# A change to a kernel

A Trainium2 kernel in raw Bass. Each change is traced through the code before it is run; then its result is given, and at the end why.

## The inputs

From the reference program:

~~~python
D_MODEL = 1024
BATCH = 1
SEQ = 512
DEPTH = 2
MEM_LEN = 256
Q_BLOCK = 128
NSA_Q_BLOCK = 32
N_BUCKETS = 32
MAX_DISTANCE = 128
RMS_EPS = 1e-6
ROPE_THETA = 10000.0
NEG_INF = -1e30
D_FF = 2816
A_HEADS = 8
A_KV = 2
A_GRP = A_HEADS // A_KV
A_DH = 64
CMP_LEN = 32
CMP_STRIDE = 16
SLC_LEN = 64
SLC_TOP = 16
WIN = 512
FORCE_BONUS = 1e3
B_HEADS = 8
B_DH = 64
IDX_HEADS = 8
IDX_DH = 32
IDX_TOPK_MAX = 256
C_HEADS = 8
C_Q_RANK = 256
C_KV_RANK = 128
C_DN = 64
C_DR = 32
C_DV = 64
D_HEADS = 4
D_DH = 64
D_DV = 128
X_HEADS = 4
X_DH = 128
N_BIAS_HEADS = A_HEADS + B_HEADS + D_HEADS
EV_SIZES = (A_HEADS * A_DH, 6 * A_KV * A_DH, 3 * A_HEADS,
            B_HEADS * B_DH, B_DH, B_DH, IDX_HEADS * IDX_DH, IDX_DH, IDX_HEADS)
EV_IN = sum(EV_SIZES)
EV_OUT = A_HEADS * A_DH + B_HEADS * B_DH
OD_SIZES = (C_Q_RANK, C_KV_RANK, C_DR, D_HEADS * 2 * D_DH, D_HEADS * 2 * D_DH, D_HEADS * D_DV)
OD_IN = sum(OD_SIZES)
OD_OUT = C_HEADS * C_DV + D_HEADS * D_DV
~~~

The reference program's inputs, by name, type and shape:

~~~text
x: float32 [1, 512, 1024]
mem: float32 [1, 256, 1024]
rel_bias_table: float32 [32, 20]
norm_pre: float32 [2, 4, 1024]
norm_post: float32 [2, 4, 1024]
mem_norm: float32 [2, 1024]
ffn_wg: float32 [2, 2, 1024, 2816]
ffn_wu: float32 [2, 2, 1024, 2816]
ffn_wd: float32 [2, 2, 2816, 1024]
ev_w_in: float32 [1, 1024, 2240]
ev_cmp_pe: float32 [1, 2, 32, 64]
ev_cmp_w: float32 [1, 2, 32, 64, 64]
ev_w_out: float32 [1, 1024, 1024]
od_w_in: float32 [1, 1024, 1952]
od_q_norm: float32 [1, 256]
od_kv_norm: float32 [1, 128]
od_w_uq: float32 [1, 256, 768]
od_w_ukv: float32 [1, 128, 1024]
od_lambda: float32 [1, 4, 64]
od_subln: float32 [1, 128]
od_w_out: float32 [1, 1024, 1024]
xa_wq: float32 [2, 1024, 512]
xa_wkv: float32 [2, 1024, 1024]
xa_wo: float32 [2, 512, 1024]
~~~

## The kernel

This version passes the check below. Parts that the changes do not touch are left out, as marked.

~~~python
import math
import numpy as np
import concourse.bass as bass
from concourse import mybir
F32, F32R, BF16, I32 = mybir.dt.float32, mybir.dt.float32r, mybir.dt.bfloat16, mybir.dt.int32
ACT, ALU = mybir.ActivationFunctionType, mybir.AluOpType
P = 128
D, T, MEM, DFF, DEPTH = 1024, 512, 256, 2816, 2
KC = D // P
NT = T // P
MT = MEM // P
FC = DFF // P
BUCKETS, MAX_DIST = 32, 128
A_HEADS, B_HEADS, C_HEADS, D_HEADS, X_HEADS = 8, 8, 8, 4, 4
BIAS_HEADS = A_HEADS + B_HEADS + D_HEADS
DH, IDX_HEADS, IDX_DH, TOPK = 64, 8, 32, 128
# ... lines 17 to 19 left out
DN, DR, DV = 64, 32, 128
# ... lines 21 to 24 left out
LINE = T + P - 1
# ... lines 26 to 29 left out
HALF = (slice(0, T // 2), slice(T // 2, T))
LAG = (0, 0, 2, 5)
FIRST_LAG = (0, 3, 5, 7)
FIRST_SUMS, FIRST_TURN = 9, 11
HALVED = {1: (7,), 3: (4, 5, 6, 7), 4: (7,), 5: (7,), 7: (4, 5, 6, 7), 8: (7,)}
# ... lines 35 to 41 stand in the diff
IQ, IK, VG, KB, QB, KCMP, VCMP, KS, VS, KW, VW, QA = 0, 2, 3, 4, 5, 9, 10, 11, 12, 13, 14, 15
CQ, CKV, KR, DQ, DK, DVT = 0, 2, 3, 4, 8, 12
# ... lines 44 to 49 left out
def plan():
# ... lines 51 to 69 left out
    add("uq", 2, C_HEADS)
# ... lines 71 to 74 left out
    return units, chunks, u
def attention_jobs():
# ... lines 77 to 88 stand in the diff
    UNIT, CHUNK, N_UNITS = plan()
    JOBS = attention_jobs()
    JOB0 = [sum(len(j) for j in JOBS[:n]) for n in range(len(JOBS))]
    base = -(-nc.sbuf_base // LINE_BYTES) * LINE_BYTES
    class Region:
        def __init__(self, at):
            self.at = at
        def put(self, name, shape, dt):
            size = int(np.prod(shape[1:])) * (2 if dt == BF16 else 4)
            t = nc.alloc_sbuf_tensor_at(name, shape, dt, offset=self.at)
# ... lines 99 to 106 stand in the diff
    w_hi = [keep.put(f"w_hi{j}", [P, KC * P], F32R) for j in range(R)]
    w_lo = [keep.put(f"w_lo{j}", [P, KC * P], F32R) for j in range(R)]
    at_h = keep.at
    h_hi = keep.put("h_hi", [P, KC, T], F32R)
    h_lo = keep.put("h_lo", [P, KC, T], F32R)
    y_ffn = Region(at_h).put("y_ffn", [P, KC, T], F32)
    r_sb = keep.put("r_tok", [P, T], F32)
    sq = [keep.put(f"sq{j}", [P, T], F32) for j in range(2)]
    sq_sum = keep.put("sq_sum", [P, T], F32)
    step = [keep.put(f"step{j}", [P, T], F32) for j in range(2)]
# ... lines 117 to 133 left out
    def attention_buffers(m, tag):
        return ([m.put(f"{tag}_logit{j}", [P, T], F32) for j in range(N_LOGIT)],
                [m.put(f"{tag}_prob{j}", [P, T], F32) for j in range(N_PROB)],
                [m.put(f"{tag}_probT{j}", [P, T], F32) for j in range(N_PROBT)])
# ... lines 138 to 145 stand in the diff
    cmp_prob = m.put("cmp_prob", [P, 2, NT, 2 * GC], F32)
    at = m.at
    ev_bufs = attention_buffers(m, "ev")
    n = Region(at)
    cmp_w = n.put("cmp_w", [P, 2, CMP_LEN // 2, DH], F32)
    cmp_x = n.put("cmp_x", [P, 2, CMP_LEN // 2, 2, N_CMP], F32)
    vcT = n.put("v_cmpT", [DH, 2, N_CMP], F32)
    ev_causal = n.put("ev_causal", [P, T], F32)
    taken_mask = m.put("sel_mask", [P, NT - 1, T], BF16)
    ev_strip = [m.put(f"ev_strip{j}", [P, T], F32) for j in range(4)]
# ... lines 156 to 177 left out
    od_causal = n.put("od_causal", [P, T], F32)
# ... lines 179 to 185 left out
    mla_v = n.put("mla_v", [P, NT, T], F32)
# ... lines 187 to 206 left out
    lines_dram = nc.dram_tensor("bias_lines", [BIAS_HEADS, LINE + 1], F32, kind="Internal").ap()
    line_rows = nc.dram_tensor("bias_line_rows", [BIAS_HEADS, P, LINE + 1], F32, kind="Internal").ap()
    bank = [nc.alloc_psum_tensor(f"bank{b}", [P, 512], F32) for b in range(8)]
    B_STAT, B_RT = 4, 5
    B_T, B_O = (6, 7), (3, 4)
# ... lines 212 to 216 left out
    def bank_of(name, c, half=0):
        kind = name.rstrip("0123")
        if kind in ("up", "ev_in", "od_in") and c == R:
# ... lines 220 to 227 left out
        half, c = divmod(i, KC)
# ... lines 229 to 237 left out
    def sem(name):
        sems.setdefault(name, nc.alloc_semaphore(name))
        return sems[name]
# ... lines 241 to 262 left out
    hi_done = sem("hi_done")
    lo_done = sem("lo_done")
    dve_done = sem("dve_done")
    turned = sem("turned")
    rows_done = sem("rows_done")
# ... lines 268 to 271 left out
    k_lo_pool = sem("k_lo_pool")
# ... lines 273 to 279 left out
    probT_copied = sem("probT_copied")
    pv_done = sem("pv_done")
    coef_done = sem("coef_done")
    scaled = sem("scaled")
    idx_done = sem("idx_done")
    relu_done = sem("relu_done")
# ... lines 286 to 292 stand in the diff
    mla_chunk = sem("mla_chunk")
    v_made = sem("v_made")
# ... lines 295 to 315 left out
    for kind, k in [("pre", 0), ("post", 1), ("pre", 1), ("mem", 0), ("post", 2), ("pre", 2), ("post", 3), ("pre", 3),
# ... lines 317 to 326 left out
        n_cp += kind in ("pre", "mem")
    ADD, n_add = {}, 0
    for kind, k in [("post", 1), ("mem", 0), ("post", 2), ("post", 3), ("post", 4), ("post", 5), ("mem", 1), ("post", 6),
                    ("post", 7), ("post", 8)]:
        ADD[kind, k] = n_add
        n_add += 7 if kind == "mem" else HALVED.get(k, (7,))[0] - 1
# ... lines 333 to 336 left out
    LAST0 = {s: sum(1 for k in range(1, s) if k in HALVED) for s in range(9)}
# ... lines 338 to 344 stand in the diff
    TURN, n_turn = {}, 1
    for name, k in [("vg", 1), ("ev_v", 2), ("xv0", 4), ("dv", 4), ("xv1", 4)]:
        TURN[name] = n_turn
        n_turn += k
    V_ROWS = {"vg": 2, "ev_v": 3, "xv0": 10, "dv": 14, "xv1": 18}
    ev_heads = [h for f in range(A_HEADS // 2) for h in (f, f + 4)] + list(range(A_HEADS, A_HEADS + B_HEADS))
    STRIPS = {0: (ev_heads, ev_strip, [sem(f"ev_strip_in{j}") for j in range(4)], 2),
              2: (list(range(A_HEADS + B_HEADS, BIAS_HEADS)), od_strip, [sem(f"od_strip_in{j}") for j in range(3)], 1)}
    EV_POS = {h: k for k, h in enumerate(ev_heads)}
    def kind_of(job):
        phase, (kind, h, i) = job
        w = P * (i + 1)
# ... lines 357 to 368 stand in the diff
            g, k = h // 4, EV_POS[h]
# ... lines 370 to 384 stand in the diff
                     v=[dv[:, h, j, :] for j in range(i + 1)], parts=[(0, w, od_strip[h % 3][:, off:off + w], None)],
# ... lines 386 to 393 stand in the diff
                     out=(h, slice(0, P), q), strip=None)
# ... lines 395 to 397 left out
    OUT_KEY = ["ev_o", "xo0", None, "od_o", "xo1"]
    SUB_AT = 5
    BUFS = [ev_bufs, x_bufs, od_bufs, od_bufs, x_bufs]
    INFO = [[kind_of((p, job)) for job in jobs] for p, jobs in enumerate(JOBS)]
    n_turns = 0
    for infos in INFO:
        for n, info in enumerate(infos):
            info["turn"] = n_turns
            n_turns += info["turns"]
# ... lines 407 to 418 stand in the diff
        n_fill += count
# ... lines 420 to 424 left out
    def dv_bank(h):
        return B_T[(INFO[2][DV_STEP[h] - TURN_AT]["turn"] + 1) % 2 if h else TURN["dv"] % 2]
    def probs_of(phase, s):
        kind, f, i = JOBS[phase][s]
        return cmp_prob[:, f % 2, i, :] if kind == "cmp" else BUFS[phase][1][s % N_PROB]
# ... lines 430 to 444 left out
    def q_head(g):
        chunk, e = q_chunk(g), DH * (g % 2)
        other = DH - e
        return ev[e:e + DH, chunk, :], q_st[g % 4][e:e + DH, :], q_st[g % 4][other:other + DH, :]
    with nc.Block() as block:
        @block.sync
        def _(sp):
            def load(j, src, cols):
                sp.dma_start(raw[j][:, 0:cols], src).then_inc(raw_loaded[j], 16)
# ... lines 454 to 509 left out
        def _(pool):
# ... lines 511 to 535 left out
            def pre_norm(s):
                for c in range(1, KC):
                    pool.wait_ge(sq_done, SQ["pre", s]["sq"] + c + 1)
# ... lines 539 to 541 left out
            def pre_norm_halves(s):
                n = PRE_ADD[s]
                for half, last in enumerate((KC - 1, POOL_LAST)):
                    total = sq_sum[:, HALF[half]]
                    for c in range(1, last + 1):
                        pool.wait_ge(sq_done, SQ["pre", s]["sq"] + KC * half + c + 1)
# ... lines 548 to 566 left out
            def q_parts(k0, k1):
                if k0 == 0:
                    pool.wait_ge(relu_done, (NT - 1) * IDX_HEADS)
                    pool.wait_ge(rows_done, V_ROWS["vg"] + 1)
                for k in range(k0, k1):
                    src, hi, lo = q_head(k)
                    if k == 3:
                        pool.wait_ge(mask_done, 1)
                    if k >= 4:
                        last = max(n for n, info in enumerate(INFO[0]) if info["strip"] == k - 4 and info["k_lo"] is not None)
                        pool.wait_ge(qk_done, last + 1)
                    pool.wait_ge(chunk_out, CHUNK["ev_in"] + q_chunk(k) + 1)
                    pool.tensor_scalar(hi, src, 1.0, 0.0, ALU.mult, ALU.add).then_inc(q_hi_done, 1)
                    pool.wait_ge(q_hi_done, k + 1)
                    pool.tensor_tensor(lo, src, hi.bitcast(F32), ALU.subtract).then_inc(q_lo_done, 1)
                    pool.wait_ge(q_lo_done, k + 1)
            def cmp_tokens(n):
# ... lines 584 to 587 left out
                e = slice(DH * g, DH * g + DH)
                proj = ev[e, (KCMP, VCMP)[kv], :]
                blocks = bass.AP(proj.tensor, proj.offset + odd,
                                 [list(proj.ap[0]), [2, CMP_LEN // 2], [CMP_STRIDE, N_CMP]])
                pe_ = cmp_pe[e, kv, odd:CMP_LEN:2].unsqueeze(2).to_broadcast([DH, CMP_LEN // 2, N_CMP])
# ... lines 593 to 605 stand in the diff
                pool.wait_ge(k_lo_pool, 9)
# ... lines 607 to 623 left out
            for n in range(2):
                if n == 1:
# ... lines 626 to 632 left out
                    for k in range(4):
                        rows = slice(DR * k, DR * k + DR)
# ... lines 635 to 643 left out
        def _(pe):
# ... lines 645 to 677 left out
            def half_sums(s, half):
                key, first = ("post", s), HALVED[s][0]
                pe.wait_ge(sq_added, ADD[key] + first - 1)
                pe.wait_ge(sq_done, SQ[key]["sq"] + first + (half + 1) * len(HALVED[s]) - half)
# ... lines 682 to 765 left out
            def first_pre_norm():
                for t in range(KC + FIRST_LAG[-1]):
                    for k in range(R):
# ... lines 769 to 771 left out
                        if k == 0:
                            pe.wait_ge(hi_done, c + 1)
                            pe.wait_ge(lo_done, c + 1)
# ... lines 775 to 785 left out
                pe.wait_ge(rows_done, 2)
# ... lines 787 to 826 left out
            def turn_rows(key, k, src, tiles, to=None):
                n = TURN[key] + k
                to = B_T[n % 2] if to is None else to
                for i in range(tiles):
                    mm = pe.transpose(bank[to][:, P * i:P * i + P], src[:, P * i:P * i + P], ident[:])
                mm.then_inc(turned, 1)
            def attention(phase, hooks={}):
                infos, j0 = INFO[phase], JOB0[phase]
                probTs = BUFS[phase][2]
                n = len(infos)
                def logit(s):
# ... lines 838 to 841 left out
                    if info["mask"] is not None and JOBS[phase][s][1] == 0:
                        pe.wait_ge(mask_done, JOBS[phase][s][2])
                    if phase == 2 and s == 1:
                        pe.wait_ge(mla_ready, 3)
                    if phase == 2 and JOBS[2][s][2] == 0 and JOBS[2][s][0] == "diff0":
                        pe.wait_ge(chunk_out, CHUNK["od_in"] + OD_ORDER.index(DK + JOBS[2][s][1]) + 1)
                    out = bank[banks[s % len(banks)]][:, 0:info["w"]]
                    if phase == 3 and s < 3:
                        pe.wait_ge(q_nope, 4 + 4 + s + 2)
# ... lines 851 to 858 stand in the diff
                    if info["k_lo"] is not None:
                        pe.matmul(out, info["q"], info["k"], start=True, stop=False)
# ... lines 861 to 863 left out
                    if info["mask"] is not None:
                        mm = pe.matmul(out, ident_bf[:], info["mask"], start=False, stop=True)
                    mm.then_inc(qk_done, 1)
                def turn(s):
                    j, info = j0 + s, infos[s]
                    if not info["turns"]:
                        return
                    t, prob = info["turn"], probs_of(phase, s)
                    pe.wait_ge(scaled, j + 1)
                    if t >= infos[0]["turn"] + 2:
                        pe.wait_ge(probT_copied, t - 1)
                    if phase == 2 and s + TURN_AT - 2 in DV_STEP.values():
                        pe.wait_ge(rows_done, V_ROWS["dv"] + 1 + list(DV_STEP.values()).index(s + TURN_AT - 2) + 1)
                    for b in range(info["blocks"]):
                        mm = pe.transpose(bank[B_T[t % 2]][0:info["rows"], P * b:P * b + P],
                                          prob[:, P * b:P * b + info["rows"]], ident[:])
# ... lines 880 to 901 stand in the diff
                    if TURN_AT <= s < n + TURN_AT:
                        turn(s - TURN_AT)
# ... lines 904 to 907 left out
            def out_projection(name, s, mem):
# ... lines 909 to 917 left out
                def fill(share):
                    if share == 0:
                        pe.wait_ge(lo_done, SPLIT[f"mem{mem}"] + KC)
# ... lines 921 to 925 left out
            def even_mixer(s):
# ... lines 927 to 949 left out
                pe.wait_ge(rows_done, V_ROWS["vg"] + 1)
# ... lines 951 to 955 left out
                pe.wait_ge(rows_done, V_ROWS["vg"] + 1)
                for k, src in enumerate((VS, VW)):
                    pe.wait_ge(chunk_out, c0 + src + 1)
                    turn_rows("ev_v", k, ev[:, src, :], NT)
                pe.wait_ge(aux_in, AUX["ev"])
                for kv in range(2):
                    pe.wait_ge(cmp_x_done, 4 * kv + 4)
                    for l in range(CMP_LEN // 2):
                        mm = pe.matmul(bank[4 + kv][0:DH, 0:2 * N_CMP], cmp_w[:, kv, l, :], cmp_x[:, kv, l, :, :],
                                       start=l == 0, stop=l == CMP_LEN // 2 - 1)
                    mm.then_inc(cmp_done, 1)
                pe.wait_ge(rows_done, V_ROWS["ev_v"] + 5)
                for g in range(2):
                    mm = pe.transpose(bank[4][0:N_CMP, P + DH * g:P + DH * g + DH], vcT[:, g, :], ident[0:DH, 0:DH])
                mm.then_inc(cmp_done, 1)
# ... lines 971 to 977 stand in the diff
            def cross(s, n):
                pre_norm_by_halves(s, f"xq{n}")
                for h in range(X_HEADS):
                    if h >= 2:
                        pe.wait_ge(rows_done, V_ROWS[f"xv{n}"] + h - 1)
                    pe.wait_ge(chunk_out, CHUNK[f"xkv{n}"] + X_HEADS + h + 1)
                    turn_rows(f"xv{n}", h, xkv[:, X_HEADS + h, :], MT)
                pe.wait_ge(rows_done, V_ROWS[f"xv{n}"] + X_HEADS)
# ... lines 986 to 988 left out
                pe.wait_ge(lo_done, SPLIT[f"xo{n}"] + X_HEADS)
# ... lines 990 to 1011 left out
            def odd_mixer(s):
                pre_norm(s, "od_in")
                c0 = CHUNK["od_in"]
                pe.wait_ge(sq_done, SQ["cq", 0]["sq"] + 2)
                sums(sq[0], NT, True, False)
                sums(sq[1], NT, False, True).then_inc(stat_done, 1)
# ... lines 1018 to 1020 left out
                pe.wait_ge(sq_done, SQ["ckv", 0]["sq"] + 1)
                sums(sq[0], NT, True, True).then_inc(stat_done, 1)
# ... lines 1023 to 1027 left out
                pe.wait_ge(rows_done, V_ROWS["dv"] + 1)
# ... lines 1029 to 1059 left out
                pe.wait_ge(lo_done, SPLIT["ckv"] + 1)
# ... lines 1061 to 1083 left out
                def turn_sub(h):
                    if h:
                        pe.wait_ge(sub_normed, h)
                    for i in range(NT):
                        r = rs[:, 3, NT * h + i:NT * h + i + 1].to_broadcast([P, P])
# ... lines 1089 to 1095 stand in the diff
            pe.wait_ge(ones_set, 3)
            pe.matmul(bank[6][0:BIAS_HEADS, 0:512], table[:], onehot[:, 0:512], start=True, stop=True)
            pe.matmul(bank[7][0:BIAS_HEADS, 0:LINE + 1 - 512], table[:], onehot[:, 512:LINE + 1], start=True,
                      stop=True).then_inc(turned, 1)
# ... lines 1100 to 1108 left out
        def _(act):
            def pre_norm_parts(s):
# ... lines 1111 to 1115 left out
                for c in range(KC):
                    act.wait_ge(x_done, X0[s] + c + 1)
                    g = G_PRE + KC * s + c
                    act.activation(h_hi[:, c, :], x[:, c, :], ACT.Copy, scale=gains[:, g:g + 1]).then_inc(hi_done, 1)
                    square(c)
            def first_norm_parts():
                for c in range(KC):
                    copy = bank[(B_STAT, B_RT)[c % 2]]
                    act.wait_ge(x_in[c], 16)
                    if c >= 2:
                        act.wait_ge(lo_done, c - 1)
                    g = G_PRE + c
                    act.activation(copy[:].bitcast(F32R), x[:, c, :], ACT.Copy, scale=gains[:, g:g + 1]).then_inc(first_hi, 1)
                    act.activation(h_hi[:, c, :], x[:, c, :], ACT.Copy, scale=gains[:, g:g + 1]).then_inc(hi_done, 1)
                for c in range(KC):
                    if c in (1, 2):
                        act.wait_ge(lo_done, KC if c == 1 else KC - 1)
# ... lines 1133 to 1135 left out
            def pre_norm_halves(s, name, y):
# ... lines 1137 to 1143 left out
                for i in range(2 * KC):
# ... lines 1145 to 1149 left out
                    act.activation(hi_copy, x[:, c, t], ACT.Copy, scale=gains[:, g:g + 1]).then_inc(hi_copied, 1)
                    act.activation(h_hi[:, c, t], x[:, c, t], ACT.Copy, scale=gains[:, g:g + 1]).then_inc(hi_done, 1)
                    square(i)
                pre_norm_r(s)
            def first_half(s, name, y, c):
                src = bank[bank_of(name, c)][:, HALF[0]]
                act.wait_ge(half_done, HALF0[s] + c - HALVED[s][0] + 1)
                act.activation(post_buf(s, c)[:, HALF[0]], src, ACT.Square).then_inc(sq_done, 1)
                act.activation(y[:, c, HALF[0]], src, ACT.Copy).then_inc(half_copied, 1)
            def last_half(s, name, y, c):
                src = bank[bank_of(name, c, 1)][:, HALF[1]]
# ... lines 1161 to 1164 left out
                act.activation(post_buf(s, c)[:, HALF[1]], src, ACT.Square).then_inc(last_sq if c == KC - 1 else sq_done, 1)
                act.activation(y[:, c, HALF[1]], src, ACT.Copy).then_inc(chunk_out, 1)
            def pre_norm_r(s):
                act.wait_ge(r_turned, SQ["pre", s]["rt"] + 1)
                act.activation(r_sb[:], bank[B_RT][:], ACT.Copy).then_inc(r_copied, 1)
# ... lines 1170 to 1172 left out
            def squares(s, name, y, n0=0, n1=KC):
                key = ("post", s)
                last_unit = UNIT[name] + LAST_UNITS[name.rstrip("0123")]
                for c in range(n0, n1):
                    src = y[:, c, :]
                    if c == KC - 1:
                        act.wait_ge(unit_done, last_unit)
                        src = bank[(CHUNK[name] + c) % R][:]
# ... lines 1181 to 1184 left out
                    act.activation((sq_sum if c == 0 else sq[c % 2])[:], src, ACT.Square).then_inc(sq_done, 1)
# ... lines 1186 to 1205 left out
            def copy_rows(key, k, dst, tiles, frm=None):
                n = TURN[key] + k
# ... lines 1208 to 1218 stand in the diff
                act.dma_start(bufs[k % len(bufs)][:], src).then_inc(strip_in[k % len(bufs)], 16)
            def first_strips(phase):
                for k in range(len(STRIPS[phase][1])):
                    load_strip(phase, k)
            def attention(phase, hooks={}, early={}):
                infos, j0 = INFO[phase], JOB0[phase]
                logits, _, probTs = BUFS[phase]
                if phase in STRIPS:
                    heads, bufs, _, size = STRIPS[phase]
                def exp(s):
# ... lines 1229 to 1235 left out
                    if s >= N_PROB:
                        act.wait_ge(probT_done, infos[s - N_PROB]["turn"] + 1)
# ... lines 1238 to 1242 left out
                def copy(s):
# ... lines 1244 to 1248 left out
                    if t >= infos[0]["turn"] + N_PROBT:
                        act.wait_ge(pv_done, t - N_PROBT + 1)
                    w = P * info["blocks"]
                    act.activation(probTs[t % N_PROBT][0:info["rows"], 0:w], bank[B_T[t % 2]][0:info["rows"], 0:w],
                                   ACT.Copy).then_inc(probT_copied, 1)
                def output_leaves(s):
                    f = infos[s]["out"][0]
                    act.wait_ge(pv_done, infos[s]["turn"] + 1)
                    src = bank[B_O[f % 2]]
                    if phase == 2:
# ... lines 1259 to 1266 stand in the diff
                    if TURN_AT <= s < len(infos) + TURN_AT:
                        copy(s - TURN_AT)
                    if s < len(infos):
                        exp(s)
                    if s > OUT_AT and infos[s - OUT_AT - 1]["ends"]:
                        output_leaves(s - OUT_AT - 1)
                    if s in hooks:
                        hooks[s]()
            def memory(n, split_key):
                act.wait_ge(lo_done, SPLIT[split_key] + KC)
                act.dma_start(mem_sb[:], a["mem"]).then_inc(aux_in, 16)
                act.wait_ge(aux_in, AUX[f"mem{n}"])
                for c in range(KC):
                    g = G_MEM + KC * n + c
                    act.activation(mem_hi[:, c, :], mem_sb[:, c, :], ACT.Copy, scale=gains[:, g:g + 1]).then_inc(hi_done, 1)
# ... lines 1282 to 1285 left out
            def memory_r(n):
                act.wait_ge(r_turned, SQ["mem", n]["rt"] + 1)
                act.activation(r_mem[:], bank[B_RT][:, 0:MEM], ACT.Copy).then_inc(r_copied, 1)
            def even_mixer(s):
                pre_norm_halves(s, "down0", y_ffn)
                act.dma_start(cmp_w[:], a["cmp_w"]).then_inc(aux_in, 16)
                act.dma_start(cmp_pe[:], a["cmp_pe"]).then_inc(aux_in, 16)
# ... lines 1293 to 1299 stand in the diff
                for k in range((NT - 1) * IDX_HEADS):
                    i = 1 + k // IDX_HEADS
# ... lines 1302 to 1307 left out
                def k_high(n):
                    for half in range(2):
                        act.activation(k_st[n][0][DH * half:DH * half + DH, :], k_rows(n), ACT.Copy).then_inc(k_hi_done, 1)
# ... lines 1311 to 1314 left out
                act.wait_ge(chunk_out, c0 + KW + 1)
                k_high(2)
# ... lines 1317 to 1326 stand in the diff
                    act.activation(kc[DH * g:DH * g + DH, GC * g:GC * g + N_CMP], bank[4][0:DH, N_CMP * g:N_CMP * g + N_CMP],
                                   ACT.Copy).then_inc(rows_done, 1)
                act.wait_ge(cmp_done, 2)
                act.activation(vcT[:], bank[5][0:DH, 0:2 * N_CMP], ACT.Copy).then_inc(rows_done, 1)
                act.wait_ge(cmp_done, 3)
                for g in range(2):
                    cols = slice(DH * g, DH * g + DH)
                    act.activation(vc[GC * g:GC * g + N_CMP, cols], bank[4][0:N_CMP, P + DH * g:P + DH * g + DH],
                                   ACT.Copy).then_inc(rows_done, 1)
# ... lines 1336 to 1346 left out
            def odd_mixer(s):
# ... lines 1348 to 1350 left out
                for k in range(2):
                    act.wait_ge(chunk_out, c0 + CQ + k + 1)
                    act.activation(sq[k][:], od[:, CQ + k, :], ACT.Square).then_inc(sq_done, 1)
                act.wait_ge(chunk_out, c0 + CKV + 1)
                act.wait_ge(stat_done, SQ["cq", 0]["stat"] + 1)
                act.activation(sq[0][:], od[:, CKV, :], ACT.Square).then_inc(sq_done, 1)
                for k in range(2):
                    act.wait_ge(mla_ready, k + 1)
                    act.activation(cq_hi[:, k, :], od[:, CQ + k, :], ACT.Copy).then_inc(hi_done, 1)
                copy_rows("dv", 0, dv[:, 0, :, :], NT)
                act.wait_ge(mla_ready, 3)
                act.activation(ckv_hi[:], od[:, CKV, :], ACT.Copy).then_inc(hi_done, 1)
# ... lines 1363 to 1366 left out
                act.dma_start(od_causal[:], a["consts"][:, C_CAUSAL:C_CAUSAL + T]).then_inc(aux_in, 16)
                b0 = CHUNK["uq"]
                act.wait_ge(krope_done, 1)
                act.dma_start(mla_k[DN:DN + DR, :, :],
                              step[1][DN:DN + DR, :].unsqueeze(1).to_broadcast([DR, C_HEADS, T])).then_inc(krope_in, 16)
                for i in range(1, NT):
                    act.wait_ge(v_made, i)
                    act.activation(mla_v[:, i, :], bank[4 + i][:], ACT.Copy).then_inc(q_nope, 1)
                for k in range(4):
                    up_ready(act, 1, k)
                    src = bank[(b0 + k) % R]
                    act.activation(mla_q[0:DN, 2 * k + 1, :], src[DN:P, :], ACT.Copy).then_inc(chunk_out, 1)
                    act.activation(mla_q[0:DN, 2 * k, :], src[0:DN, :], ACT.Copy).then_inc(q_nope, 1)
                act.wait_ge(v_made, NT)
                act.activation(mla_v[:, 0, :], bank[4][:], ACT.Copy).then_inc(q_nope, 1)
                for k in range(4):
                    up_ready(act, 2, k)
                    act.activation(mla_k[0:DN, 2 * k, :], bank[(b0 + k) % R][0:DN, :], ACT.Copy).then_inc(q_nope, 1)
                def sub_high(h):
                    act.wait_ge(sub_normed, h + 1)
                    act.activation(h_hi[:, 4 + h, :], diff_o[:, h, :], ACT.Copy).then_inc(sub_hi, 1)
# ... lines 1388 to 1401 left out
            act.wait_ge(turned, 1)
# ... lines 1403 to 1412 left out
            rows = bass.AP(lines_dram.tensor, 0, [[LINE + 1, BIAS_HEADS], [0, P], [1, LINE + 1]])
# ... lines 1414 to 1423 left out
        def _(dve):
# ... lines 1425 to 1569 left out
            def ffn(s, f):
                u0, c0 = UNIT[f"up{f}"], CHUNK[f"up{f}"]
                def pair(i, first, p, gate_bank):
# ... lines 1573 to 1593 left out
            def memory(n):
                key = ("mem", n)
                for c in range(KC):
                    g = G_MEM + KC * n + c
                    dve.wait_ge(hi_done, SPLIT[f"mem{n}"] + c + 1)
                    dve.scalar_tensor_tensor(mem_lo[:, c, :], mem_sb[:, c, :], gains[:, g:g + 1],
                                             mem_hi[:, c, :].bitcast(F32), ALU.mult, ALU.subtract).then_inc(lo_done, 1)
                    if c:
                        dve.wait_ge(sq_done, SQ[key]["sq"] + c + 1)
# ... lines 1603 to 1605 left out
            def attention(phase, hooks={}):
                infos, j0 = INFO[phase], JOB0[phase]
# ... lines 1608 to 1630 left out
                def scale(s):
# ... lines 1632 to 1640 left out
                    for g, (at, w, _, gate_) in enumerate(info["parts"]):
                        out, r = prob[:, at:at + w], coef[:, j % 8, g:g + 1]
                        if gate_ is None:
                            ins = dve.tensor_scalar(out, out, r, None, ALU.mult)
                        else:
                            ins = dve.tensor_scalar(out, out, r, gate_, ALU.mult, ALU.mult)
# ... lines 1647 to 1655 stand in the diff
                        invert(s - SCALE_AT)
                        scale(s - SCALE_AT)
                    if s < n:
                        logit(s)
                    if phase != 2 and s > OUT_AT + 1 and infos[s - OUT_AT - 2]["ends"]:
# ... lines 1661 to 1663 left out
            def even_mixer(s):
                out = [0]
                def leave_next():
                    c = out[0]
                    if c < EV_IN:
                        leave("ev_in", c, c + 1, ev[:, c, :], r_sb[:])
# ... lines 1670 to 1677 stand in the diff
                small(dve.tensor_scalar(gates[:], gates[:], 1.0, None, ALU.add))
                small(dve.reciprocal(gates[:], gates[:]))
# ... lines 1680 to 1682 left out
                for k in range((NT - 1) * IDX_HEADS):
                    i, h = 1 + k // IDX_HEADS, k % IDX_HEADS
                    w = P * (i + 1)
                    off = T - w
# ... lines 1687 to 1692 left out
                    dve.scalar_tensor_tensor(sc, relu[k % IDX_RING][:, 0:w], ev_v[:, 2, i, 88 + h:89 + h],
                                             sc if h else ev_causal[:, off:off + w], ALU.mult,
# ... lines 1695 to 1701 stand in the diff
                    for i, (best, sc) in enumerate(tiles_):
                        if k:
                            dve.wait_ge(dve_done, at - NT + 2 + i)
                        dve.max(best, sc).then_inc(dve_done, 1)
                    for i, (best, sc) in enumerate(tiles_):
# ... lines 1707 to 1731 left out
            def odd_mixer(s):
# ... lines 1733 to 1737 left out
                for key, d, cs, g0, lo in ((("cq", 0), 2 * P, (CQ, CQ + 1), G_Q, (cq_lo[:, 0, :], cq_lo[:, 1, :])),
# ... lines 1739 to 1745 left out
                    for k, c in enumerate(cs):
                        hi = cq_hi[:, k, :] if key[0] == "cq" else ckv_hi[:]
                        dve.wait_ge(hi_done, SPLIT[key[0]] + k + 1)
                        dve.tensor_tensor(lo[k], od[:, c, :], hi.bitcast(F32), ALU.subtract).then_inc(lo_done, 1)
# ... lines 1750 to 1755 left out
                dve.tensor_tensor(step[1][e, :], step[1][e, :], step[0][e, :], ALU.add).then_inc(krope_done, 1)
# ... lines 1757 to 1762 left out
                for k in range(4):
                    rows = slice(DR * k, DR * k + DR)
                    dve.tensor_tensor(mla_q[e, 4 + k, :], rope_x[2][rows, :], rope_x[3][rows, :], ALU.add).then_inc(rope_added, 1)
                for k in range(4):
                    up_ready(dve, 2, k)
                    dve.tensor_copy(mla_k[0:DN, 2 * k + 1, :], bank[(CHUNK["uq"] + k) % R][DN:P, :]).then_inc(chunk_out, 1)
# ... lines 1769 to 1825 left out
    half = DR // 2
# ... lines 1827 to 1844 left out
def kernel(x, mem, rel_bias_table, norm_pre, norm_post, mem_norm, ffn_wg, ffn_wu, ffn_wd,
# ... lines 1846 to 1865 left out
    pair = [qa[:, DH * h:DH * h + DH] for c in range(4) for h in (c, c + 4)]
# ... lines 1867 to 1869 left out
    rows = [w[DH * h:DH * h + DH] for c in range(4) for h in (c, c + 4)] + [w[A_HEADS * DH:]]
# ... lines 1871 to 1875 left out
    cq, ckv, kr, rest = w[:, :256], w[:, 256:384], w[:, 384:416], w[:, 416:]
# ... lines 1877 to 1899 left out
~~~

## The check

Each version is built for the chip and then run in the instruction-level simulator with its race detector on. The run must end, and the outputs must be finite and agree with the reference within bounds. A version can fail by a data race, a semaphore race, a deadlock, NaN or inf, wrong values, a read of memory that it has not written, or a refusal by the build. The simulator fills memory that was never written with NaN and refuses most reads of bytes that still belong to an earlier tile. The race detector takes semaphore waits and drains, with what follows from them, as order. Queue order serves between TensorE's matmuls and transposes, except in the row-tile case below; on another engine it does not order a compute instruction's write after an earlier compute instruction's read, whatever the distance. It also counts as data races, when nothing orders them, two engines on one PSUM bank and 32-partition quadrant, reads included; two matmuls from different row tiles of one tiling mode into one bank and quadrant; and two Pool instructions in which different Q7 cores both read or both write the same 16 partitions, the cores being counted from each operand's start partition. A wait on an engine's compute instruction covers its earlier compute instructions. Most reads of SBUF or PSUM bytes last written under another tensor's name are refused, padding included.

## Change 1, to the kernel above

~~~diff
--- before.py
+++ after.py
@@ -35,7 +35,7 @@
 POOL_LAST = 5
 N_LOGIT, N_PROB, N_PROBT = 3, 5, 3
 IDX_RING = 4
-K_ORDER = (0, 2, 1, 3)
+K_FIRST = {2: 2, 3: 4, 6: 6, 7: 8}
 SCALE_AT, TURN_AT, OUT_AT = 3, 4, 6
 DOWN_TILES = (8, 7, 7)
 EV_IN, OD_IN = 19, 16
@@ -77,12 +77,13 @@
     even = []
     for f in range(A_HEADS // 2):
         for short in range(NT // 2):
-            for kind, h in (("cmp", f), ("slc", f), ("win", f), ("slc", f + 4), ("win", f + 4)):
-                even += [(kind, h, short), (kind, h, NT - 1 - short)]
-    even += [("dsa", h + e, i) for h in range(0, B_HEADS, 2) for short in range(NT // 2) for e in range(2)
-             for i in (short, NT - 1 - short)]
+            lengths = (short, NT - 1 - short)
+            even += [("cmp", f, i) for i in lengths]
+            even += [(kind, h, i) for kind in ("slc", "win") for i in lengths for h in (f, f + 4)]
+    even += [("dsa", h + e, i) for h in range(0, B_HEADS, 2) for short in range(NT // 2)
+             for i in (short, NT - 1 - short) for e in range(2)]
     diff = [(f"diff{e}", h, i) for h in range(D_HEADS) for i in range(NT) for e in range(2)]
-    mla = [("mla", h, i) for h in range(C_HEADS) for i in range(NT)]
+    mla = [("mla", h + e, i) for h in range(0, C_HEADS, 2) for i in range(NT) for e in range(2)]
     cross = [("x", h, i) for h in range(X_HEADS) for i in range(NT)]
     return [even, cross, diff, mla, cross]
 def build(nc, a):
@@ -99,8 +100,6 @@
             self.at += -(-size // LINE_BYTES) * LINE_BYTES
             assert self.at <= nc.sbuf_usable_end, (name, self.at)
             return t
-    def view_rows(t):
-        return t[:].rearrange("p (i d) -> p i d", i=NT)
     keep = Region(base)
     x = keep.put("x_res", [P, KC, T], F32)
     raw = [keep.put(f"w_raw{j}", [P, KC * P], F32) for j in range(R)]
@@ -138,8 +137,6 @@
     m = Region(at_var)
     ev = m.put("ev_proj", [P, EV_IN, T], F32)
     ev_v = m.put("ev_v_rows", [P, 3, NT, P], F32)
-    v_pad = [[ev_v[:, 0, :, :], view_rows(step[0])], [ev_v[:, 1, :, :], view_rows(step[1])],
-             [ev_v[:, 2, :, :], view_rows(sq[1])]]
     gates = m.put("gates", [P, NT, 3 * A_HEADS], F32)
     kc = m.put("k_cmp", [P, 2 * GC], F32)
     vc = m.put("v_cmp", [P, P], F32)
@@ -286,7 +283,6 @@
     idx_added = sem("idx_added")
     cmp_zero = sem("cmp_zero")
     cmp_done = sem("cmp_done")
-    pad_zero = sem("pad_zero")
     gate_exp = sem("gate_exp")
     lam_exp = sem("lam_exp")
     q_nope = sem("q_nope")
@@ -338,7 +334,7 @@
     COPIED0 = {s: sum(len(HALVED[k]) for k in range(1, s) if k in HALVED) for s in range(9)}
     SPLIT, n_split = {}, 0
     for name, k in [("pre0", 8), ("pre1", 16), ("ev_o", 8), ("mem0", 8), ("pre2", 8), ("xo0", 4), ("pre3", 16),
-                    ("pre4", 16), ("pre5", 16), ("cq", 2), ("ckv", 1), ("od_o", C_HEADS), ("mem1", 8), ("pre6", 8),
+                    ("pre4", 16), ("pre5", 16), ("cq", 2), ("ckv", 1), ("od_o", C_HEADS // 2), ("mem1", 8), ("pre6", 8),
                     ("xo1", 4), ("pre7", 16)]:
         SPLIT[name] = n_split
         n_split += k
@@ -357,12 +353,12 @@
         q = slice(P * i, P * i + P)
         off = T - P - P * i
         s = dict(blocks=i + 1, rows=P, w=w, mask=None, k_lo=None, scale=-DH ** -0.5)
-        s.update(opens=True, closes=True, turns=True)
+        s.update(opens=True, closes=True, turns=True, pair=None)
         if kind == "cmp":
             n = 8 * i + 7
             bias = lambda k: ev_strip[k % 4][:, off + CMP_LEN - 1:off + CMP_LEN + CMP_STRIDE * (n - 1):CMP_STRIDE]
             s.update(w=2 * GC, blocks=1, rows=2 * GC, q=ev[:, QA + h, q], k=kc[:], v=[vc[0:2 * GC, :]],
-                     out=(h, slice(0, P), q), closes=False, strip=2 * h + 1,
+                     out=(h, slice(0, P), q), strip=2 * h + 1,
                      parts=[(GC * g, n, bias(2 * h + g), gates[:, i, 3 * (h + 4 * g):3 * (h + 4 * g) + 1]) for g in range(2)])
             return s
         if kind in ("slc", "win"):
@@ -370,15 +366,16 @@
             b = ("slc", "win").index(kind)
             n = 2 * b + g
             s.update(q=q_st[k % 4][:, q], k=k_st[n][0][:, 0:w], k_lo=k_st[n][1][:, 0:w], strip=k,
-                     v=[v_pad[b][g][:, j, :] for j in range(i + 1)],
-                     out=(h % 4, slice(0, P), q), opens=False, closes=n == 3,
+                     v=[ev_v[:, b, j, DH * g:DH * g + DH] for j in range(i + 1)], pair=g,
+                     out=(h % 4, slice(DH * g, DH * g + DH), q),
                      parts=[(0, w, ev_strip[k % 4][:, off:off + w], gates[:, i, 3 * h + b + 1:3 * h + b + 2])])
         elif kind == "dsa":
             g = A_HEADS + h
             s.update(q=q_st[g % 4][:, q], k=k_st[4][0][:, 0:w], k_lo=k_st[4][1][:, 0:w], strip=g,
-                     v=[v_pad[2][h % 2][:, j, :] for j in range(i + 1)],
-                     parts=[(0, w, ev_strip[g % 4][:, off:off + w], None)], opens=h % 2 == 0, closes=h % 2 == 1,
-                     out=(4 + h // 2, slice(0, P), q), mask=taken_mask[:, i - 1, 0:w] if i else None)
+                     v=[ev_v[:, 2, j, 0:DH] for j in range(i + 1)], pair=h % 2,
+                     parts=[(0, w, ev_strip[g % 4][:, off:off + w], None)],
+                     out=(4 + h // 2, slice(DH * (h % 2), DH * (h % 2) + DH), q),
+                     mask=taken_mask[:, i - 1, 0:w] if i else None)
         elif kind.startswith("diff"):
             e = int(kind[-1])
             s.update(q=od[64 * e:64 * e + DH, DQ + h, q], k=od[64 * e:64 * e + DH, DK + h, 0:w], strip=h,
@@ -386,8 +383,9 @@
                      out=(h, slice(0, P), q), turns=e > 0)
         elif kind == "mla":
             s.update(q=mla_q[0:DN + DR, h, q], k=mla_k[0:DN + DR, h, 0:w], scale=-(DN + DR) ** -0.5,
-                     v=[mla_v[:, j, P * (h // 2):P * (h // 2) + P] for j in range(i + 1)],
-                     parts=[(0, w, od_causal[:, off:off + w], None)], strip=None, out=(h, slice(0, P), q))
+                     v=[mla_v[:, j, DN * h:DN * h + DN] for j in range(i + 1)], pair=h % 2,
+                     parts=[(0, w, od_causal[:, off:off + w], None)], strip=None,
+                     out=(h // 2, slice(DN * (h % 2), DN * (h % 2) + DN), q))
         else:
             s.update(q=xq[:, h, q], k=xkv[:, h, :], scale=-P ** -0.5, w=MEM, blocks=MT,
                      v=[xv[:, h, j, :] for j in range(MT)], parts=[(0, MEM, zero[:, 0:1].to_broadcast([P, MEM]), None)],
@@ -407,12 +405,9 @@
             after = infos[n + 1]["out"][0] if n + 1 < len(infos) else None
             info["ends"] = after != info["out"][0]
             if infos is INFO[0]:
-                info["opens"] = n == 0 or infos[n - 1]["ends"]
-                info["closes"] = info["ends"]
-    def out_rows(phase, f):
-        if JOBS[phase][0][0] != "mla":
-            return slice(0, P), f
-        return slice(DV // 2 * (f % 2), DV // 2 * (f % 2) + DV // 2), f // 2
+                info["opens"] = n == 0 or infos[n - 1]["ends"] or (info["pair"] == 1 and infos[n - 1]["opens"])
+                info["closes"] = info["ends"] or (info["pair"] == 0 and n + 2 == len(infos)) or (
+                    info["pair"] == 0 and infos[n + 2]["out"][0] != info["out"][0])
     fill_of, fill_end, n_fill = [], {}, 8 * OD_FIRST
     for at_step, count in enumerate(OD_FILL):
         fill_of.append([divmod(n, KC) for n in range(n_fill, n_fill + count)])
@@ -593,13 +588,13 @@
                 pool.tensor_tensor(cmp_x[DH * odd:DH * odd + DH, kv, :, g, :], blocks, pe_, ALU.add).then_inc(cmp_x_done, 1)
                 pool.wait_ge(cmp_x_done, n + 1)
             def k_low():
-                for k, n in enumerate(K_ORDER):
+                for n in range(4):
                     pool.wait_ge(k_hi_done, 2 * n + 2)
                     e = slice(DH * (n % 2), DH * (n % 2) + DH)
                     for half in range(2):
                         pool.tensor_tensor(k_st[n][1][DH * half:DH * half + DH, :], k_rows(n),
                                            k_st[n][0][e, :].bitcast(F32), ALU.subtract).then_inc(k_lo_pool, 1)
-                        pool.wait_ge(k_lo_pool, 2 * k + half + 1)
+                        pool.wait_ge(k_lo_pool, 2 * n + half + 1)
             def kb_low():
                 pool.wait_ge(k_hi_done, 9)
                 pool.tensor_tensor(k_st[4][1][:], ev[:, KB, :], k_st[4][0][:].bitcast(F32), ALU.subtract).then_inc(k_lo_pool, 1)
@@ -851,8 +846,8 @@
                         pe.wait_ge(chunk_out, CHUNK["uq"] + 8 + s + 2)
                     if phase == 0 and JOBS[0][s][2] == 0 and JOBS[0][s][0] in ("slc", "dsa"):
                         pe.wait_ge(q_lo_done, info["strip"] + 1)
-                    if phase == 0 and s in (1, 2, 3, 4):
-                        pe.wait_ge(k_lo_pool, 2 * s)
+                    if phase == 0 and s in K_FIRST:
+                        pe.wait_ge(k_lo_pool, K_FIRST[s])
                     if phase == 0 and JOBS[0][s] == ("dsa", 0, 0):
                         pe.wait_ge(k_lo_pool, 9)
                     more = info["mask"] is not None
@@ -880,22 +875,25 @@
                     mm.then_inc(probT_done, 1)
                 def output(s):
                     info = infos[s]
-                    if not info["turns"]:
+                    if not info["turns"] or info["pair"] == 1:
                         return
-                    t = info["turn"]
+                    jobs = infos[s:s + 1] if info["pair"] is None else infos[s:s + 2]
                     chunk, features, tokens = info["out"]
-                    pe.wait_ge(probT_copied, t + 1)
+                    pe.wait_ge(probT_copied, jobs[-1]["turn"] + 1)
                     if chunk >= 2 and info["opens"] and tokens.start == 0 and features.start == 0:
                         if phase == 2:
                             pe.wait_ge(sub_sq, chunk - 1)
                         else:
                             pe.wait_ge(lo_done, SPLIT[OUT_KEY[phase]] + chunk - 1)
-                    for b, v in enumerate(info["v"]):
-                        mm = pe.matmul(bank[B_O[chunk % 2]][features, tokens], v,
-                                       probTs[t % N_PROBT][0:info["rows"], P * b:P * b + P],
-                                       start=info["opens"] and b == 0, stop=info["closes"] and b == info["blocks"] - 1,
-                                       skip_group_check=phase == 0)
-                    mm.then_inc(pv_done, 1)
+                    last = info["blocks"] - 1
+                    for b in range(last + 1):
+                        for job in jobs:
+                            mm = pe.matmul(bank[B_O[chunk % 2]][job["out"][1], tokens], job["v"][b],
+                                           probTs[job["turn"] % N_PROBT][0:info["rows"], P * b:P * b + P],
+                                           start=job["opens"] and b == 0, stop=job["closes"] and b == last,
+                                           skip_group_check=phase == 0)
+                            if b == last:
+                                mm.then_inc(pv_done, 1)
                 for s in range(n + OUT_AT):
                     if s < n:
                         logit(s)
@@ -971,7 +969,6 @@
                 chunks("ev_in", EV_IN, EV_IN - 2, h_hi, h_lo)
                 pe.wait_ge(chunk_out, c0 + EV_IN)
                 pe.wait_ge(rows_done, V_ROWS["ev_v"] + 2 + 5)
-                pe.wait_ge(pad_zero, 6)
                 attention(0)
                 pe.wait_ge(lo_done, SPLIT["ev_o"] + KC)
                 out_projection("ev_out", s, 0)
@@ -1089,7 +1086,7 @@
                         mm = pe.transpose(bank[B_RT][:, P * i:P * i + P], r, ident[:])
                     mm.then_inc(sub_turned, 1)
                 attention(3, {SUB_AT * (h + 1): lambda h=h: turn_sub(h) for h in range(D_HEADS)})
-                pe.wait_ge(lo_done, SPLIT["od_o"] + C_HEADS)
+                pe.wait_ge(lo_done, SPLIT["od_o"] + C_HEADS // 2)
                 pe.wait_ge(sub_lo, D_HEADS)
                 out_projection("od_out", s, 1)
             pe.wait_ge(start_in, 16 * 3)
@@ -1208,11 +1205,6 @@
                 act.wait_ge(turned, n + 1)
                 src = bank[B_T[n % 2] if frm is None else frm][:, 0:P * tiles].rearrange("p (i t) -> p i t", i=tiles)
                 act.activation(dst, src, ACT.Copy).then_inc(rows_done, 1)
-            def copy_half(key, k, dst, frm, to):
-                n = TURN[key] + k
-                act.wait_ge(turned, n + 1)
-                src = bank[B_T[n % 2]][:].rearrange("p (i t) -> p i t", i=NT)[:, :, frm:frm + DH]
-                return act.activation(dst[:, :, to:to + DH], src, ACT.Copy)
             def load_strip(phase, k):
                 heads, bufs, strip_in, _ = STRIPS[phase]
                 src = bass.AP(line_rows.tensor, P * (LINE + 1) * heads[k] + P - 1, [[LINE, P], [1, T]])
@@ -1259,8 +1251,7 @@
                         act.activation(diff_o[:, f, :], src[:], ACT.Copy).then_inc(diff_out, 1)
                         act.activation(diff_sq[:, f, :], src[:], ACT.Square).then_inc(sub_sq, 1)
                     else:
-                        rows, chunk = out_rows(phase, f)
-                        act.activation(h_hi[rows, chunk, :], src[rows, :], ACT.Copy).then_inc(hi_done, 1)
+                        act.activation(h_hi[:, f, :], src[:], ACT.Copy).then_inc(hi_done, 1)
                 for s in range(len(infos) + OUT_AT + 1):
                     if s in early:
                         early[s]()
@@ -1293,7 +1284,6 @@
                 act.dma_start(ev_causal[:], a["consts"][:, C_CAUSAL:C_CAUSAL + T]).then_inc(aux_in, 16)
                 act.wait_ge(lines_out, 32)
                 first_strips(0)
-                copy_half("vg", 0, v_pad[2][1], 0, DH)
                 copy_rows("vg", 0, ev_v[:, 2, :, :], NT)
                 act.wait_ge(rows_done, V_ROWS["vg"] + 1)
                 act.activation(gates[:], ev_v[:, 2, :, DH:DH + 3 * A_HEADS], ACT.Exp, scale=-1.0).then_inc(gate_exp, 1)
@@ -1317,10 +1307,8 @@
                 k_high(3)
                 act.wait_ge(cmp_x_done, 8)
                 act.activation(k_st[4][0][:], ev[:, KB, :], ACT.Copy).then_inc(k_hi_done, 1)
-                act.wait_ge(pad_zero, 5)
                 for b in range(2):
-                    copy_half("ev_v", b, v_pad[b][0], 0, 0)
-                    copy_half("ev_v", b, v_pad[b][1], DH, DH).then_inc(rows_done, 1)
+                    copy_rows("ev_v", b, ev_v[:, b, :, :], NT)
                 act.wait_ge(cmp_zero, 3)
                 act.wait_ge(cmp_done, 1)
                 for g in range(2):
@@ -1647,9 +1635,8 @@
                     ins.then_inc(scaled, 1)
                 def low(s):
                     f = infos[s]["out"][0]
-                    rows, chunk = out_rows(phase, f)
                     dve.wait_ge(hi_done, SPLIT[OUT_KEY[phase]] + f + 1)
-                    dve.tensor_tensor(h_lo[rows, chunk, :], bank[B_O[f % 2]][rows, :], h_hi[rows, chunk, :].bitcast(F32),
+                    dve.tensor_tensor(h_lo[:, f, :], bank[B_O[f % 2]][:], h_hi[:, f, :].bitcast(F32),
                                       ALU.subtract).then_inc(lo_done, 1)
                 for s in range(n + OUT_AT + 2):
                     if SCALE_AT <= s < n + SCALE_AT:
@@ -1670,8 +1657,6 @@
                         out[0] += 1
                 for _ in range(R + 1):
                     leave_next()
-                for tile, at_ in ((v_pad[0][0], DH), (v_pad[0][1], 0), (v_pad[1][0], DH), (v_pad[1][1], 0), (v_pad[2][1], 0)):
-                    dve.memset(tile[:, :, at_:at_ + DH], 0.0).then_inc(pad_zero, 1)
                 for tile in (kc, vc, cmp_prob):
                     dve.memset(tile[:], 0.0).then_inc(cmp_zero, 1)
                 dve.wait_ge(gate_exp, 1)
@@ -1695,7 +1680,6 @@
                                              ALU.add).then_inc(idx_added, 1)
                 dve.wait_ge(idx_added, (NT - 1) * IDX_HEADS)
                 leave_next()
-                dve.memset(v_pad[2][0][:, :, DH:P], 0.0).then_inc(pad_zero, 1)
                 tiles_ = [(top8[:, i - 1, :], score[i - 1][:, 0:P * (i + 1)]) for i in range(1, NT)]
                 for k in range(TOPK // 8):
                     at = n_small[0]
~~~

### Trace

1. Hunks in order.
 - `K_ORDER` becomes `K_FIRST`.
 - Job order changes for `even` and `mla`.
 - `view_rows`, `v_pad` and `pad_zero` go.
 - `SPLIT["od_o"]` drops from 8 to 4.
 - `kind_of` gains `pair`, 64-wide `v` and half-bank `out` for slc, win, dsa and mla.
 - `opens`/`closes` are recomputed and `out_rows` goes.
 - Pool `k_low` runs n = 0..3, and PE logit waits use `K_FIRST`.
 - PE `output` interleaves two jobs on `bank[3]` or `bank[4]`.
 - PE and ACT lose their `pad_zero` waits, and the final `od_o` wait becomes +4.
 - ACT `copy_half` becomes `copy_rows`; `output_leaves` and DVE `low` take whole chunks; the DVE memsets go.

2. K waits. Pool increments `k_lo_pool` to 2, 4, 6, 8 for n = 0, 1, 2, 3. Phase 0 starts cmp i=0, cmp i=3, slc h0, slc h4, slc h0, slc h4, win h0, win h4. Job 2 reads n=0 and waits 2; job 3 reads n=1 and waits 4; job 6 reads n=2 and waits 6; job 7 reads n=3 and waits 8. Each count is exact.

3. Value rows. `copy_rows("ev_v", b, ev_v[:, b, :, :], NT)` writes all 128 features, with one `rows_done` per b as before. Columns 64g..64g+63 hold group g, as the old padded tiles did. For dsa, `ev_v[:, 2, j, 0:DH]` comes from `copy_rows("vg", ...)`. PE waits `V_ROWS["ev_v"] + 2 + 5` before attention. `mla_v` at 64h matches the old output rows 64*(h%2) of the 128-wide block.

4. Does losing `pad_zero` 6 free a logit bank too early? PE still waits `chunk_out, c0 + EV_IN`, and the DVE `leave_next()` after `idx_added` belongs to that count. ACT's row copies follow the relu loop in its program, so the `rows_done` wait covers the relu reads. Kept by those two waits.

5. PSUM flags, phase 0. Job 0 (cmp) has `start`, writes 128 rows and clears bits across the bank. Jobs 2 and 3 have `opens` false: both accumulate on columns 0:128, rows 0:64 and 64:128. Cmp i=3 overwrites clear columns 384:512. At the first dsa pair, member 0 opens because the previous job ends; member 1 opens because `infos[n - 1]["opens"]` is true. Starts clear quadrants 0-1 and 2-3 separately, which is the zero-region rule in the Trainium skill's PSUM page. `closes` reads n+2 only when it exists. For mla each member starts its own two quadrants, so interleaving b leaves the partner's bits alone. Both members contract from partition 0, so no second row tile appears.

6. Probability ring of three. Pairs start at even positions: cmp gives 2 jobs per round, slc and win 4 each. Take pair (8, 9): `output(8)` runs at PE iteration 14 and waits `probT_copied` 10. ACT's copy of turn 9 needs `pv_done` 7, and pair (6, 7) gave 8 at iteration 12. Turn 10, at PE iteration 14, needs `probT_copied` 9, whose copy needs `pv_done` 6. Turn 11 at iteration 15 needs 10. No cycle. The copy of turn 11 needs `pv_done` 9, met by job 8's last matmul. At the tail, the last member 1 returns at once, since its matmuls were issued with member 0.

7. Block counts inside a pair: `lengths` with `for h in (f, f + 4)`, dsa with e innermost, mla with e innermost. Both members share i. Masks: dsa h=0 waits `mask_done` i before h=1 reads that mask.

8. Mla at head 1, now job 1. ACT produces `q_nope` 3 (v), 4 (even q), 1 (v), 4 (even k), total 12. Job 0 waits 10, covering all ACT q writes, v and k heads 0 and 2. Job 1 waits `chunk_out` base+11. With ACT's four increments in, DVE has given at least 7, three of them odd-k copies if its first four precede them, so head 1's k is written. DVE's rope adds for heads 4..7 come before those copies. The wait for the other rope rows is in left-out lines.

9. Output leaving, phase 3. `out[0]` is now h//2, so `ends` is true four times. ACT gives 4 `hi_done` and DVE 4 `lo_done`. Chunk 2 waits `SPLIT["od_o"] + 1`, which chunk 0's low supplies; chunk 3 waits +2. PE's final wait is +4. Heads 2f and 2f+1 in rows 0:64 and 64:128 of chunk f give the old layout. The sub chunks 4..7 use `sub_hi` and `sub_lo`, counted apart.

10. Who else counts eight after `od_o`? ACT `memory(n, split_key)` opens with `act.wait_ge(lo_done, SPLIT[split_key] + KC)`, KC = 8, and the diff leaves it. `SPLIT` places mem0 right after ev_o (8) and mem1 right after od_o. Formerly `SPLIT["od_o"] + 8` equalled the base of mem1, because C_HEADS equals KC. Now mem1's base is `SPLIT["od_o"] + 4`, so with that key the target lies four inside mem1.

11. Can those four arrive? The mem1 `lo_done` increments come from DVE `memory`, which first waits `hi_done, SPLIT["mem1"] + c + 1`. Those `hi_done` increments come from ACT after its wait. With key `od_o`, ACT waits on DVE and DVE on ACT: a cycle on every schedule. Keys `cq` or `ckv` would also overshoot (cq+8 is mem1+1, ckv+8 is mem1+3). Only a key at `pre5` or earlier stays safe. The calls are in left-out lines, so the key is not confirmed. The parallel with ev_o, whose eight splits directly precede mem0, fits the wait's evident purpose: the mixer's outputs have been split before `mem_sb` is loaded.

12. Weighing. The pairing, flags, ring, row copies and K order close on printed lines. The open point is the unchanged `+ KC` in `memory` against the shortened `od_o`, which would stop ACT and DVE with certainty if the key is `od_o`. A smaller risk is the group check on two open mla groups in one bank, though their quadrants are disjoint. The forecast is a hang at the second memory norm, held with moderate confidence because the call line is not printed.

Verdict before the run: it deadlocks (chance of passing: 46 in 100).

### Result

The version deadlocked.

~~~text
DeadlockException: Deadlock detected!
simulate(): machine quiescent with 17 timeline(s) still parked — deadlock:
  Core 0: DVE waits for ACT, ACT waits for DVE.
  The program has branches, so an instruction said to be still to come may never run.
  Core 0: DVE is stuck at I-17804 (TensorScalarPtr, kernel.py:1587): hi_done (Sem125) is 107 and must be >= 108. ACT I-14257 (Activation, kernel.py:1272) would add 1, but comes 1 instruction after I-14255, where ACT is stuck; 35 more instructions would add to it.
  Core 0: ACT is stuck at I-14255 (DMACopy, kernel.py:1268): lo_done (Sem126) is 107 and must be >= 111. DVE I-17804 (TensorScalarPtr, kernel.py:1587) would add 1, but DVE is stuck at it; 35 more instructions would add to it.
  Core 0: SP is stuck at I-18614 (FusedRegOps, just before kernel.py:448): split_done (Sem106) is 274 and must be >= 275. P
~~~

## Trying a fix

Steps 10 and 11 found it. `SPLIT["od_o"]` is 103, so ACT's 111 is 103 + `KC`, likely from an `od_o` key, against mem1's base 107. DVE's 108 is that base plus one. `memory` should wait for its own base, which stays 32 for `mem0`.

~~~diff
--- before.py
+++ after.py
@@ -1265,5 +1265,5 @@
                         hooks[s]()
             def memory(n, split_key):
-                act.wait_ge(lo_done, SPLIT[split_key] + KC)
+                act.wait_ge(lo_done, SPLIT[f"mem{n}"])
                 act.dma_start(mem_sb[:], a["mem"]).then_inc(aux_in, 16)
                 act.wait_ge(aux_in, AUX[f"mem{n}"])
~~~

ACT now waits for 107, which DVE has already reached, and mem1's own increments follow this wait through `hi_done`, so they cannot race it. For `mem0` the target 32 equals `ev_o` plus 8. All mla outputs had already left at the hang, so their waits and group checks are largely behind. What remains is a race report or wrong values, or an old count of eight in the left-out part of `out_projection`; these weigh little. Chance of passing: 87 in 100.

The patched version passed the check.

The pass confirms that `SPLIT[f"mem{n}"]` ends the cycle and that no second fault lay behind it in the simulator; the patched version was not run on a chip. The patch cures the fault. It takes back no part of the change, and ACT still waits for all four mixer splits. `split_key` is now unused in the printed line and could go. The feared old count of eight in the left-out part of `out_projection` did not show.

## Why change 1 failed

The rule comes from the code and the message: a wait can never pass if its target needs increments that depend on an instruction its own engine issues only after the wait. In the kernel before the change `od_o` had `C_HEADS` = 8 increments, equal to `KC`, so the base of `od_o` plus `KC` was exactly the base of mem1. With four increments the target of 111 lies four past the new base of 107, and those four come from DVE's `memory`, which needs ACT's `hi_done` from after the wait. A chip would hang too (not run), because the semaphore cycle is in the instruction streams.

The trace in hindsight. The forecast before the run was right. Steps 10 and 11 decided it, and they hold. The asides also recount: cq is 100, so cq + 8 = 108 is mem1 + 1; ckv is 102, so 110 is mem1 + 3. Step 11 inferred the key `od_o`, since the call stands in left-out lines; the message's target fits no other key named there. Step 8 rested partly on left-out rope waits and on an assumed order of the first four increments. Step 12's doubt about the group check is settled: the patched version keeps the same two groups in one bank, and it passed. Its pass also clears the pairing, ring and K order, in the simulator only.

To carry over. When a change alters how many increments a stage gives to a shared running semaphore, find every wait that adds a separate constant to that stage's base. Here `KC` matched the stage's count only because it equalled `C_HEADS`.
